# A change to a kernel

A Trainium2 kernel in raw Bass. Each change is traced through the code before it is run; then its result is given, and at the end why.

## The inputs

From the reference program:

~~~python
D_MODEL = 2048
BATCH = 1
SEQ = 256
DEPTH = 1
FOX_HEADS = 8
FOX_HEAD_DIM = 128
FOX_WIDTH = FOX_HEADS * FOX_HEAD_DIM
SWA_Q_HEADS = 16
SWA_KV_HEADS = 2
SWA_HEAD_DIM = 64
SWA_WIDTH = SWA_Q_HEADS * SWA_HEAD_DIM
SWA_KV_WIDTH = SWA_KV_HEADS * SWA_HEAD_DIM
WINDOW = 128
Q_BLOCK = 128
ROPE_THETA = 10000.0
PLE_DIM = 256
NORM_EPS = 1e-6
SPLIT_SIZES = (
    FOX_WIDTH,
    FOX_WIDTH,
    FOX_WIDTH,
    FOX_WIDTH,
    FOX_HEADS,
    SWA_WIDTH,
    SWA_KV_WIDTH,
    SWA_KV_WIDTH,
    SWA_WIDTH,
    D_MODEL,
    D_MODEL,
)
N_IN = sum(SPLIT_SIZES)
kernel_name = "fox_swa_sink_gated_hybrid"
_drawn_inputs = setup_inputs
def setup_inputs(seed: int = 0) -> dict:
    key = jax.random.key(seed)
    ks = jax.random.split(key, 16)
    f32 = jnp.float32
    x = jax.random.normal(ks[0], (BATCH, SEQ, D_MODEL), f32)
    p = jax.random.normal(ks[1], (DEPTH, BATCH, SEQ, PLE_DIM), f32)
    offset = jax.random.randint(ks[2], (BATCH, 1), 0, 1024, dtype=jnp.int32)
    positions = (offset + jnp.arange(SEQ, dtype=jnp.int32)[None, :]).astype(jnp.int32)
    pre_norm_g = 1.0 + 0.05 * jax.random.normal(ks[3], (DEPTH, D_MODEL), f32)
    w_in = jax.random.normal(ks[4], (DEPTH, D_MODEL, N_IN), f32) * D_MODEL ** -0.5
    b_forget = jax.random.uniform(ks[5], (DEPTH, FOX_HEADS), f32, 1.0, 4.0)
    sinks = 0.5 * jax.random.normal(ks[6], (DEPTH, SWA_Q_HEADS), f32)
    w_o_fox = jax.random.normal(ks[7], (DEPTH, FOX_WIDTH, D_MODEL), f32) * FOX_WIDTH ** -0.5
    w_o_swa = jax.random.normal(ks[8], (DEPTH, SWA_WIDTH, D_MODEL), f32) * SWA_WIDTH ** -0.5
    w_out = jax.random.normal(ks[9], (DEPTH, D_MODEL, D_MODEL), f32) * D_MODEL ** -0.5
    post_norm_g = 1.0 + 0.05 * jax.random.normal(ks[10], (DEPTH, D_MODEL), f32)
    w_ple = jax.random.normal(ks[11], (DEPTH, PLE_DIM, D_MODEL), f32) * PLE_DIM ** -0.5
    w_ple_gate = jax.random.normal(ks[12], (DEPTH, D_MODEL, D_MODEL), f32) * D_MODEL ** -0.5
    return {"x": x, "p": p, "positions": positions, "pre_norm_g": pre_norm_g, "w_in": w_in,
            "b_forget": b_forget, "sinks": sinks, "w_o_fox": w_o_fox, "w_o_swa": w_o_swa,
            "w_out": w_out, "post_norm_g": post_norm_g, "w_ple": w_ple, "w_ple_gate": w_ple_gate}
def setup_inputs(seed=0):
    import zlib
    import numpy as np
    out = dict(_drawn_inputs(seed))
    spreads = {}
    factors = {'sinks': 6.554}
    for name, (base, spread) in spreads.items():
        noise = np.random.default_rng([zlib.crc32(name.encode()), seed]).standard_normal(out[name].shape)
        drawn = base * np.exp(spread * noise) if base else spread * noise
        out[name] = __import__('jax').numpy.asarray(drawn.astype(out[name].dtype))
    for name, factor in factors.items():
        out[name] = (out[name] * factor).astype(out[name].dtype)
    return out
~~~

## The kernel

This version passes the check below. Parts that the changes do not touch are left out, as marked.

~~~python
from contextlib import ExitStack
import numpy as np
import concourse.bass as bass
from concourse import mybir
F32 = mybir.dt.float32
F32R = mybir.dt.float32r
I32 = mybir.dt.int32
ACT = mybir.ActivationFunctionType
ALU = mybir.AluOpType
AX = mybir.AxisListType
P = 128
D_MODEL, SEQ = 2048, 256
FOX_HEADS, FOX_DIM = 8, 128
FOX_WIDTH = FOX_HEADS * FOX_DIM
SWA_HEADS, SWA_KV, SWA_DIM = 16, 2, 64
SWA_WIDTH = SWA_HEADS * SWA_DIM
KV_WIDTH = SWA_KV * SWA_DIM
GROUP = SWA_HEADS // SWA_KV
PLE_DIM = 256
EPS = 1e-6
ROPE_THETA = 10000.0
HALF = SWA_DIM // 2
MASKED = -1e30
NT = SEQ // P
KT = D_MODEL // P
N = 512
UK = 2
RING = 4
NC = D_MODEL // N
UPC = KT // UK
UPO = FOX_WIDTH // P // UK
_SIZES = (FOX_WIDTH,) * 4 + (FOX_HEADS, SWA_WIDTH, KV_WIDTH, KV_WIDTH, SWA_WIDTH, D_MODEL, D_MODEL)
C_QA, C_KA, C_VA, C_ZA, C_F, C_QB, C_KB, C_VB, C_ZB, C_GA, C_GB = np.cumsum((0,) + _SIZES[:-1]).tolist()
KVF = 2 * KV_WIDTH + FOX_HEADS
CHUNKS = [("kvf", 0, C_KB), ("qb", 0, C_QB), ("qb", 1, C_QB + N), ("zb", 0, C_ZB), ("zb", 1, C_ZB + N)]
for _g in range(2):
    CHUNKS += [("qa", _g, C_QA + _g * N), ("ka", _g, C_KA + _g * N),
               ("va", _g, C_VA + _g * N), ("za", _g, C_ZA + _g * N)]
NCH = len(CHUNKS)
U_MIX = NCH * UPC
MIX_UNITS = 2 * UPC + 2 * UPO
E0, E1 = 1, NC - 1
U_E0 = U_MIX + NC * MIX_UNITS
U_OUT = U_E0 + E0
U_E1 = U_OUT + NC * UPC
U_GATE = U_E1 + E1
U_END = U_GATE + NC * UPC
G_MIX = NCH
G_E0 = G_MIX + 4 * NC
G_OUT = G_E0 + E0
G_E1 = G_OUT + NC
G_GATE = G_E1 + E1
HEADS = SWA_HEADS + FOX_HEADS
SCORES_AT = [5 * UPC + 2 * h for h in range(SWA_HEADS)] + [72, 76, 80, 84, 101, 103, 105, 107]
HEAD_AT = {u: h for h, u in enumerate(SCORES_AT)}
KVF_OUT = UPC + 3
DECAY_AT = KVF_OUT + 5
BIAS_AT = DECAY_AT + 8
T_USES = [(17, "kbT", 0), (22, "qbT", 0), (23, "qbT", 1), (30, "qbT", 2), (31, "qbT", 3), (33, "pT", 0),
          (49, "qaT", 0), (50, "qaT", 1), (57, "kaT", 0), (58, "kaT", 1),
          (81, "qaT", 2), (82, "qaT", 3), (89, "kaT", 2), (90, "kaT", 3)]
T_USES += [(u + 2, "probs", h) for h, u in enumerate(SCORES_AT)]
T_USES += [(SCORES_AT[2 * q + 1] + 5, "y", q) for q in range(SWA_HEADS // 2)]
T_USES += [(SCORES_AT[SWA_HEADS + q] + 5, "y", SWA_HEADS // 2 + q) for q in range(FOX_HEADS)]
T_USES.sort(key=lambda use: use[0])
T_INDEX = {use[1:]: i for i, use in enumerate(T_USES)}
T_AT = {}
for _u in T_USES:
    T_AT.setdefault(_u[0], []).append(_u[1:])
T_MIX = len(T_USES)
T_XN = T_MIX + 2 * NC
# ... lines 72 to 74 left out
ROUND = 12582912.0
PI_BELOW = 3.1415925
def build(nc, x, p, positions, pre_norm_g, w_in, b_forget, sinks, w_o_fox, w_o_swa, w_out, post_norm_g,
          w_ple, w_ple_gate, inv_freq, out):
    ctx = ExitStack()
    def sb(name, shape, dt=F32, stack=ctx):
        return stack.enter_context(nc.sbuf_tensor(name, shape, dt))
    def sem(name):
        return ctx.enter_context(nc.semaphore(name))
    with ctx:
        w_st = sb("w_st", [P, RING, UK, N])
        w_hi = sb("w_hi", [P, RING, UK, N], F32R)
        w_lo = sb("w_lo", [P, RING, UK, N], F32R)
        hT_hi = sb("hT_hi", [P, KT, SEQ], F32R)
        hT_lo = sb("hT_lo", [P, KT, SEQ], F32R)
# ... lines 90 to 104 left out
            x_new = sb("x_new", [P, NT, D_MODEL], stack=late)
        yT_hi = sb("yT_hi", [P, 16, SEQ], F32R)
        yT_lo = sb("yT_lo", [P, 16, SEQ], F32R)
        with ExitStack() as att:
# ... lines 109 to 128 left out
            inv_sb = sb("inv_sb", [P, HALF], stack=att)
            pos_i = sb("pos_i", [P, NT], I32, stack=att)
            pos_f = sb("pos_f", [P, NT], stack=att)
            bf_sb = sb("bf_sb", [P, FOX_HEADS], stack=att)
            sink_sb = sb("sink_sb", [P, SWA_HEADS], stack=att)
            fg = sb("fg", [P, 4, NT, FOX_HEADS], stack=att)
            log_f = sb("log_f", [P, NT, FOX_HEADS], stack=att)
            row = sb("row", [P, 6, HEADS, NT], stack=att)
        sg = sb("sg", [P, 2, NT, N])
        mT_hi = sb("mT_hi", [P, KT, SEQ], F32R)
        mT_lo = sb("mT_lo", [P, KT, SEQ], F32R)
        ple = sb("ple", [P, NT, D_MODEL])
        g2_sb = sb("g2_sb", [P, D_MODEL])
        decay_rows = probsT[0:FOX_HEADS, 0, :]
        acc = [ctx.enter_context(nc.psum_tensor(f"acc{i}", [P, NT, N], F32)) for i in range(2)]
        tp = [ctx.enter_context(nc.psum_tensor(f"tp{i}", [P, N], F32)) for i in range(2)]
        sc = ctx.enter_context(nc.psum_tensor("sc", [P, N], F32))
        ov = ctx.enter_context(nc.psum_tensor("ov", [P, N], F32))
        four = [tp[0], tp[1], sc, ov]
        w_loaded = [sem(f"w_loaded{i}") for i in range(RING)]
        f_loaded = sem("f_loaded")
        hi_ready, lo_ready, unit_done = sem("hi_ready"), sem("lo_ready"), sem("unit_done")
        acc_out = [sem("acc_out0"), sem("acc_out1")]
        t_done = sem("t_done")
        t_out = [sem("t_out0"), sem("t_out1")]
        x_loaded = [sem(f"x_loaded{i}") for i in range(UPC)]
        g1_loaded, pos_loaded, small_loaded, p_loaded = sem("g1_loaded"), sem("pos_loaded"), sem("small_loaded"), sem("p_loaded")
        late_loaded = [sem("x_res_loaded"), sem("g2_loaded")]
        ident_ready, masks_ready, const_ready = sem("ident_ready"), sem("masks_ready"), sem("const_ready")
        xT_done, hT_hi_ready, hT_ready = sem("xT_done"), sem("hT_hi_ready"), sem("hT_ready")
        sumsq_ready, ms_ready, pow_ready, r_ready = sem("sumsq_ready"), sem("ms_ready"), sem("pow_ready"), sem("r_ready")
        angle_step, angle_ready, trig_ready, nsin_ready = sem("angle_step"), sem("angle_ready"), sem("trig_ready"), sem("nsin_ready")
        k_raw, rope_step, rope_done = sem("k_raw"), sem("rope_step"), sem("rope_done")
        f_step, f_exp, f_one, f_ln, log_f_ready = sem("f_step"), sem("f_exp"), sem("f_one"), sem("f_ln"), sem("log_f_ready")
        decay_done, decay_copied, decay_stored = sem("decay_done"), sem("decay_copied"), sem("decay_stored")
        decay_spread, bias_ready = sem("decay_spread"), sem("bias_ready")
        hi_part = sem("hi_part")
        vb_ready = sem("vb_ready")
        z_tanh = sem("z_tanh")
        scores_done, row_max, neg_max, exp_done = sem("scores_done"), sem("row_max"), sem("neg_max"), sem("exp_done")
        den_ready, rec_ready, inv_ready = sem("den_ready"), sem("rec_ready"), sem("inv_ready")
        pv_done, y_ready = sem("pv_done"), sem("y_ready")
        merged_ready = sem("merged_ready")
        sq_ready = sem("sq_ready")
        ms2_step, pow2_ready, xn_ready = sem("ms2_step"), sem("pow2_ready"), sem("xn_ready")
        gate_step, result_ready = sem("gate_step"), sem("result_ready")
        stored = [sem("stored0"), sem("stored1")]
        decay_dram = nc.dram_tensor("decay_dram", (FOX_HEADS, 3 * P), F32, kind="Internal").ap()
        x_v = x.rearrange("b (t p) d -> p (b t) d", p=P)
        out_v = out.rearrange("b (t p) d -> p (b t) d", p=P)
        w_in_v = w_in.rearrange("a (k p) n -> p (a k) n", p=P)
        fox_v = w_o_fox.rearrange("a (k p) n -> p (a k) n", p=P)
        swa_v = w_o_swa.rearrange("a (k p) n -> p (a k) n", p=P)
        out_w = w_out.rearrange("a (k p) n -> p (a k) n", p=P)
        ple_w = w_ple.rearrange("a (k p) n -> p (a k) n", p=P)
        gate_w = w_ple_gate.rearrange("a (k p) n -> p (a k) n", p=P)
        def width(u):
            return KVF if isinstance(u, int) and u < UPC else N
        def t_bank(i):
            return tp[i % 2]
        def left(eng, g):
            eng.wait_ge(acc_out[g % 2], g // 2 + 1)
        def t_left(eng, i):
            eng.wait_ge(t_out[i % 2], i // 2 + 1)
        half_ready, exponents_ready = sem("half_ready"), sem("exponents_ready")
        block = ctx.enter_context(nc.Block())
        @block.sync
        def _(sp):
            def load(u, slot, view, k, cols):
                count = sp.lower_val(u - RING + 1)
                dma = sp.dma_start(w_st[:, slot, :, :], view[:, k:k + UK, cols])
                dma.wait_op(lo_ready, count, "sem-ge")
                dma.then_inc(w_loaded[slot], 16)
            for u in range(UPC):
                cols = slice(u * UK * P, (u + 1) * UK * P)
                sp.dma_start(x_in[:, :, cols], x_v[:, :, cols]).then_inc(x_loaded[u], 16)
                if u >= RING:
                    sp.wait_ge(lo_ready, u - RING + 1)
                s, k = u % RING, UK * u
                sp.dma_start(w_st[:, s, :, 0:2 * KV_WIDTH],
                             w_in_v[:, k:k + UK, C_KB:C_KB + 2 * KV_WIDTH]).then_inc(w_loaded[s], 16)
            for c in range(1, NCH):
                for j in range(UPC):
                    load(c * UPC + j, j % RING, w_in_v, UK * j, slice(CHUNKS[c][2], CHUNKS[c][2] + N))
            with sp.Fori(0, NC) as i:
                u = i * MIX_UNITS + U_MIX
                for j in range(UPC):
                    load(u + j, j % RING, w_in_v, UK * j, bass.ds(i * N + C_GA, N))
                for j in range(UPC):
                    load(u + (UPC + j), j % RING, w_in_v, UK * j, bass.ds(i * N + C_GB, N))
                for j in range(UPO):
                    load(u + (2 * UPC + j), j % RING, swa_v, UK * j, bass.ds(i * N, N))
                for j in range(UPO):
                    load(u + (2 * UPC + UPO + j), j % RING, fox_v, UK * j, bass.ds(i * N, N))
            for n in range(E0):
                load(U_E0 + n, (U_E0 + n) % RING, ple_w, 0, slice(n * N, (n + 1) * N))
            with sp.Fori(0, NC) as i:
                u = i * UPC + U_OUT
                for j in range(UPC):
                    load(u + j, (U_OUT + j) % RING, out_w, UK * j, bass.ds(i * N, N))
                    if j == UPC - 2:
                        sp.dma_start(x_res[:, :, bass.ds(i * N, N)], x_v[:, :, bass.ds(i * N, N)]).then_inc(late_loaded[0], 16)
                        sp.dma_start(g2_sb[:, bass.ds(i * N, N)],
                                     post_norm_g[0, bass.ds(i * N, N)].partition_broadcast(P)).then_inc(late_loaded[1], 16)
            for n in range(E1):
                load(U_E1 + n, (U_E1 + n) % RING, ple_w, 0, slice((E0 + n) * N, (E0 + n + 1) * N))
            with sp.Fori(0, NC) as i:
                u = i * UPC + U_GATE
                for j in range(UPC):
                    load(u + j, j % RING, gate_w, UK * j, bass.ds(i * N, N))
            sp.wait_ge(result_ready, NC)
            sp.dma_start(out_v[:, :, (NC - 1) * N:], sg[:, (NC - 1) % 2, :, :]).then_inc(stored[(NC - 1) % 2], 16)
            for s in stored:
                sp.wait_ge(s, 16 * NC // 2)
        @block.gpsimd
        def _(pool):
            pool.memset(ident[:, :], 0.0).then_inc(const_ready, 1)
            pool.wait_ge(const_ready, 1)
            pool.affine_select(out=ident[:, :], in_=ident[:, :], compare_op=ALU.not_equal, fill=1.0,
                               base=0, pattern=[[-1, P]], channel_multiplier=1).then_inc(ident_ready, 1)
            pool.dma_start(pos_i[:, :], positions).then_inc(pos_loaded, 16)
            pool.dma_start(inv_sb[:, :], inv_freq.partition_broadcast(P)).then_inc(pos_loaded, 16)
            pool.dma_start(bf_sb[:, :], b_forget[0].partition_broadcast(P)).then_inc(small_loaded, 16)
            pool.dma_start(sink_sb[:, :], sinks[0].partition_broadcast(P)).then_inc(small_loaded, 16)
            pool.memset(mask[:, :, :], 0.0)
            pool.memset(tri[:, :], -1.0).then_inc(const_ready, 1)
            pool.wait_ge(const_ready, 2)
            for m in range(2):
                for b in (0, 2):
                    v = mask[:, m, b * P:(b + 1) * P]
                    pool.affine_select(out=v, in_=v, compare_op=ALU.is_ge, fill=MASKED, base=0,
                                       pattern=[[-1, P]], channel_multiplier=1).then_inc(masks_ready, 1)
# ... lines 261 to 273 left out
            for c in range(3):
# ... lines 275 to 298 left out
                if c:
                    pool.tensor_tensor(rot[:, :, :], rtmp[:, :, :], rot[:, :, :], ALU.add).then_inc(rope_done, 1)
                else:
                    for kv in range(SWA_KV):
# ... lines 303 to 311 left out
        def _(act):
# ... lines 313 to 315 left out
            act.activation(rms[:, 1, :], half[:, :], ACT.Copy, scale=-1.0)
            act.activation(rms2[:, 1, :], half[:, :], ACT.Copy, scale=-1.0).then_inc(exponents_ready, 1)
            def w_high(u, slot, turn_):
                act.wait_ge(w_loaded[slot], turn_ * 16 + 16)
                if not isinstance(u, int) or u >= RING:
                    act.wait_ge(unit_done, u - RING + 1)
                w = N
                if width(u) == KVF:
                    w = 2 * KV_WIDTH
                    act.wait_ge(f_loaded, 16)
                    act.activation(w_hi[:, slot, :, w:KVF], w_f[:, UK * u:UK * (u + 1), :], ACT.Copy)
                act.activation(w_hi[:, slot, :, 0:w], w_st[:, slot, :, 0:w], ACT.Copy).then_inc(hi_ready, 1)
            def x_high(j):
                act.wait_ge(xT_done, j + 1)
                for k in range(2):
                    r_ = act.activation(hT_hi[:, 2 * j + k, :], four[j % 4][:, k * SEQ:(k + 1) * SEQ], ACT.Copy,
                                        scale=g1T[:, 2 * j + k:2 * j + k + 1])
                r_.then_inc(hT_hi_ready, 1)
            def evacuate(c):
                what, g, _ = CHUNKS[c]
                a = acc[c % 2]
                act.wait_ge(unit_done, UPC * (c + 1))
                if what == "kvf":
                    act.wait_ge(r_ready, 1)
# ... lines 340 to 366 left out
            def exps(h):
                act.wait_ge(neg_max, h + 1)
                b = probs[:, h % 2, :]
                for t, cols in ((0, slice(0, P)), (1, slice(P, 3 * P))):
                    r_ = act.activation(b[:, cols], b[:, cols], ACT.Exp, bias=row[:, 1, h, t:t + 1],
                                        accum_out=row[:, 2, h, t:t + 1])
                if h < SWA_HEADS:
                    r_ = act.activation(row[:, 3, h, :], row[:, 1, h, :], ACT.Exp, bias=sink_sb[:, h:h + 1])
                r_.then_inc(exp_done, 1)
            def copy_out(what, n):
# ... lines 377 to 387 left out
                else:
                    dst = {"kbT": kbT, "qbT": qbT, "qaT": qaT, "kaT": kaT}[what]
                    scale = SWA_DIM ** -0.5 if what == "qbT" else 1.0
                    act.activation(dst[:, 2 * n:2 * n + 2, :], src[:, :].rearrange("p (k s) -> p k s", s=SEQ),
                                   ACT.Copy, scale=scale).then_inc(t_out[i % 2], 1)
            def after(u):
                if u == UPC - 1:
# ... lines 395 to 404 left out
                if u == KVF_OUT + 1:
                    act.wait_ge(f_step, 3)
                    act.activation(fg[:, 2, :, :], fg[:, 1, :, :], ACT.Exp, scale=-1.0).then_inc(f_exp, 1)
                if u == KVF_OUT + 2:
                    act.wait_ge(f_one, 1)
                    act.activation(fg[:, 3, :, :], fg[:, 2, :, :], ACT.Ln).then_inc(f_ln, 1)
                if u == DECAY_AT:
                    act.wait_ge(decay_done, 1)
                    act.activation(decay_rows, sc[0:FOX_HEADS, 0:3 * P], ACT.Copy).then_inc(decay_copied, 1)
                if u == DECAY_AT + 1:
                    act.wait_ge(decay_copied, 1)
# ... lines 416 to 423 left out
            def gate_tanh(slot_g):
                for t in range(NT):
                    r_ = act.activation(sg[:, slot_g, t, :], acc[(G_MIX + slot_g) % 2][:, t, :], ACT.Tanh,
                                        scale=rms[:, 3, t:t + 1])
                r_.then_inc(acc_out[(G_MIX + slot_g) % 2], 1)
            def merged_high(i, s):
                n = T_MIX + s
                act.wait_ge(t_done, i * 2 + (n + 1))
                act.activation(mT_hi[:, bass.ds(i * 4 + 2 * s, 2), :] if not isinstance(i, int) else mT_hi[:, 4 * i + 2 * s:4 * i + 2 * s + 2, :],
                               t_bank(n)[:, :].rearrange("p (k s) -> p k s", s=SEQ), ACT.Copy, scale=0.5).then_inc(hi_part, 1)
            def mix(i):
                u = i * MIX_UNITS + U_MIX
                turn_ = i * (MIX_UNITS // RING) + (U_MIX // RING)
                for j in range(MIX_UNITS):
                    w_high(u + (j + RING), j % RING, turn_ + (j // RING + 1))
                    if isinstance(i, int):
                        after(u + j)
                    if not isinstance(i, int) and j == 1:
                        for s in range(2):
                            merged_high(i - 1, s)
                    if j in (UPC - 1, 2 * UPC - 1):
                        which = j // UPC
                        act.wait_ge(unit_done, u + (j + 1))
                        gate_tanh(which)
            for u in range(RING):
                if u == 0:
                    act.wait_ge(g1_loaded, 16)
                if u < 2:
                    x_high(u)
                w_high(u, u, 0)
            for u in range(U_MIX):
                if u < UPC - 2:
                    x_high(u + 2)
                w_high(u + RING, u % RING, u // RING + 1)
                after(u)
            mix(0)
            with act.Fori(1, NC) as i:
                mix(i)
            def last_tanh(n):
                g = G_GATE + n
                act.wait_ge(unit_done, U_GATE + UPC * (n + 1))
                if n >= 2:
                    act.wait_ge(stored[n % 2], 16 * (n // 2))
                act.activation(sg[:, n % 2, :, :], acc[g % 2][:, :, :], ACT.Tanh, scale=0.5).then_inc(acc_out[g % 2], 1)
            for u in range(U_E0, U_END):
                if u + RING < U_END:
                    w_high(u + RING, u % RING, u // RING + 1)
                if u < U_OUT or U_E1 <= u < U_GATE:
                    n = u - U_E0 if u < U_OUT else E0 + u - U_E1
                    g = G_E0 + n if n < E0 else G_E1 + n - E0
                    act.wait_ge(unit_done, u + 1)
                    act.activation(ple[:, :, n * N:(n + 1) * N], acc[g % 2][:, :, :], ACT.Copy, scale=0.5).then_inc(acc_out[g % 2], 1)
                if u == U_OUT - 1:
                    for s in range(2):
                        merged_high(NC - 1, s)
                if U_OUT <= u < U_E1 and (u - U_OUT) % UPC == UPC - 1:
                    n = (u - U_OUT) // UPC
                    act.wait_ge(unit_done, u + 1)
                    for t in range(NT):
                        act.activation(sg[:, 0, t, :], acc[(G_OUT + n) % 2][:, t, :], ACT.Square,
                                       accum_out=sumsq2[:, n, t:t + 1]).then_inc(sq_ready, 1)
                if U_GATE - 2 <= u < U_GATE + UPC - 2:
                    j = u - U_GATE + 2
                    i = T_XN + j
                    act.wait_ge(t_done, i + 1)
                    act.activation(hT_hi[:, 2 * j:2 * j + 2, :], t_bank(i)[:, :].rearrange("p (k s) -> p k s", s=SEQ),
                                   ACT.Copy).then_inc(hi_part, 1)
                if u >= U_GATE and (u - U_GATE) % UPC == UPC - 1:
                    last_tanh((u - U_GATE) // UPC)
                if u >= U_GATE + UPC and (u - U_GATE) % UPC == 1:
                    n = (u - U_GATE) // UPC - 1
                    act.wait_ge(result_ready, n + 1)
                    act.dma_start(out_v[:, :, n * N:(n + 1) * N], sg[:, n % 2, :, :]).then_inc(stored[n % 2], 16)
        @block.vector
        def _(dve):
            dve.memset(half[:, :], 0.5).then_inc(half_ready, 1)
            def angles():
                dve.wait_ge(pos_loaded, 32)
                dve.tensor_copy(pos_f[:, :], pos_i[:, :]).then_inc(angle_step, 1)
                dve.wait_ge(angle_step, 1)
                for t in range(NT):
                    for a in range(2):
                        r_ = dve.tensor_scalar(ang[:, a, t, :], inv_sb[:, :], pos_f[:, t:t + 1], None, ALU.mult)
                r_.then_inc(angle_step, 1)
                dve.wait_ge(angle_step, 2)
                for a in range(2):
                    r_ = dve.tensor_scalar(turn[:, a, :, :], ang[:, a, :, :], 1.0 / (2.0 * np.pi), 0.25 * a,
                                           ALU.mult, ALU.add)
                r_.then_inc(angle_step, 1)
                dve.wait_ge(angle_step, 3)
                dve.tensor_scalar(turn[:, :, :, :], turn[:, :, :, :], ROUND, -ROUND, ALU.add, ALU.add).then_inc(angle_step, 1)
                for n, part in enumerate((TWO_PI_1, TWO_PI_2, TWO_PI_3)):
                    dve.wait_ge(angle_step, 4 + n)
                    dve.scalar_tensor_tensor(out=ang[:, :, :, :], in0=turn[:, :, :, :], scalar=-part, in1=ang[:, :, :, :],
                                             op0=ALU.mult, op1=ALU.add).then_inc(angle_step, 1)
                dve.wait_ge(angle_step, 7)
                dve.tensor_scalar(ang[:, 1, :, :], ang[:, 1, :, :], 0.5 * np.pi, None, ALU.add).then_inc(angle_step, 1)
                dve.wait_ge(angle_step, 8)
                dve.tensor_scalar(ang[:, :, :, :], ang[:, :, :, :], PI_BELOW, -PI_BELOW, ALU.min, ALU.max).then_inc(angle_ready, 1)
            def w_low(u, slot):
                dve.wait_ge(hi_ready, u + 1)
                w = N
                if width(u) == KVF:
                    w = 2 * KV_WIDTH
                    dve.tensor_tensor(w_lo[:, slot, :, w:KVF], w_f[:, UK * u:UK * (u + 1), :],
                                      w_hi[:, slot, :, w:KVF].bitcast(F32), ALU.subtract)
                dve.tensor_tensor(w_lo[:, slot, :, 0:w], w_st[:, slot, :, 0:w], w_hi[:, slot, :, 0:w].bitcast(F32),
                                  ALU.subtract).then_inc(lo_ready, 1)
            def x_low(j):
                dve.wait_ge(hT_hi_ready, j + 1)
                for k in range(2):
                    kk = 2 * j + k
                    r_ = dve.scalar_tensor_tensor(out=hT_lo[:, kk, :], in0=four[j % 4][:, k * SEQ:(k + 1) * SEQ],
                                                  scalar=g1T[:, kk:kk + 1], in1=hT_hi[:, kk, :].bitcast(F32),
                                                  op0=ALU.mult, op1=ALU.subtract)
                r_.then_inc(hT_ready, 1)
            def split_low(dst_lo, dst_hi, n_hi, i, scale=1.0):
                dve.wait_ge(hi_part, n_hi)
                w = dst_hi.shape[1] * SEQ
                dve.scalar_tensor_tensor(out=dst_lo, in0=t_bank(i)[:, 0:w].rearrange("p (k s) -> p k s", s=SEQ), scalar=scale,
                                         in1=dst_hi.bitcast(F32), op0=ALU.mult, op1=ALU.subtract).then_inc(t_out[i % 2], 1)
            def silu(c):
                what, g, _ = CHUNKS[c]
                n = [i for i, x_ in enumerate(CHUNKS) if x_[0] in ("zb", "za")].index(c)
                v = (szb if what == "zb" else sza)[:, :, g * N:(g + 1) * N]
                dve.wait_ge(z_tanh, n + 1)
                dve.scalar_tensor_tensor(out=v, in0=v, scalar=1.0, in1=acc[c % 2][:, :, :], op0=ALU.add,
                                         op1=ALU.mult).then_inc(acc_out[c % 2], 1)
            def softmax_max(h):
                dve.wait_ge(scores_done, h + 1)
# ... lines 554 to 561 left out
                if h < SWA_HEADS:
                    dve.tensor_scalar(row[:, 1, h, :], row[:, 0, h, :], sink_sb[:, h:h + 1], -1.0, ALU.max,
                                      ALU.mult).then_inc(neg_max, 1)
                else:
                    dve.tensor_scalar(row[:, 1, h, :], row[:, 0, h, :], -1.0, None, ALU.mult).then_inc(neg_max, 1)
            def denominators(h):
                dve.wait_ge(exp_done, h + 1)
                which = 2
                if h < SWA_HEADS:
                    dve.tensor_tensor(row[:, 4, h, :], row[:, 2, h, :], row[:, 3, h, :], ALU.add).then_inc(den_ready, 1)
                    dve.wait_ge(den_ready, h + 1)
                    which = 4
                dve.reciprocal(row[:, 5, h, :], row[:, which, h, :]).then_inc(rec_ready, 1)
                dve.wait_ge(rec_ready, h + 1)
                dve.tensor_tensor(row[:, 5, h, :], row[:, 5, h, :], rms[:, 3, :], ALU.mult).then_inc(inv_ready, 1)
            def gated_values(h):
                fox = h >= SWA_HEADS
# ... lines 579 to 594 left out
            def after(u):
                if u == UPC - 2:
                    angles()
                if u == UPC:
                    dve.wait_ge(trig_ready, 1)
                    dve.tensor_scalar(trig[:, 2, :, :], trig[:, 0, :, :], -1.0, None, ALU.mult).then_inc(nsin_ready, 1)
                if u == UPC + 1:
                    dve.wait_ge(sumsq_ready, 2)
                    dve.tensor_scalar(rms[:, 0, :], sumsq[:, :], 1.0 / D_MODEL, EPS, ALU.mult, ALU.add).then_inc(ms_ready, 1)
                if u == UPC + 2:
                    dve.wait_ge(pow_ready, 1)
                    dve.tensor_scalar(rms[:, 3, :], rms[:, 2, :], 0.5, None, ALU.mult)
                    dve.tensor_scalar(rms[:, 4, :], rms[:, 2, :], FOX_DIM ** -0.5, None, ALU.mult).then_inc(r_ready, 1)
                if u == KVF_OUT:
                    left(dve, 0)
# ... lines 610 to 613 left out
                    dve.wait_ge(f_step, 1)
                    dve.tensor_scalar(fg[:, 1, :, :], fg[:, 0, :, :], -1.0, None, ALU.mult).then_inc(f_step, 1)
                    dve.wait_ge(f_step, 2)
                    dve.tensor_tensor(fg[:, 1, :, :], fg[:, 0, :, :], fg[:, 1, :, :], ALU.max).then_inc(f_step, 1)
                    dve.tensor_scalar(log_f[:, :, :], fg[:, 0, :, :], 0.0, None, ALU.min).then_inc(f_step, 1)
                if u == KVF_OUT + 1:
                    dve.wait_ge(f_exp, 1)
                    dve.tensor_scalar(fg[:, 2, :, :], fg[:, 2, :, :], 1.0, None, ALU.add).then_inc(f_one, 1)
                if u == KVF_OUT + 3:
                    dve.wait_ge(f_ln, 1)
                    dve.wait_ge(f_step, 4)
                    dve.tensor_tensor(log_f[:, :, :], log_f[:, :, :], fg[:, 3, :, :], ALU.subtract).then_inc(log_f_ready, 1)
                if u == BIAS_AT:
                    dve.wait_ge(decay_spread, 16)
                    dve.wait_ge(masks_ready, 7)
                    dve.tensor_tensor(bias[:, :, :], bias[:, :, :], mask[:, 0:1, :].to_broadcast([P, FOX_HEADS, 3 * P]),
                                      ALU.add).then_inc(bias_ready, 1)
                if u in HEAD_AT:
                    softmax_max(HEAD_AT[u])
# ... lines 633 to 643 left out
            def merged_low(i, s):
                n = T_MIX + s
                if isinstance(i, int):
                    lo, hi = (m[:, 4 * i + 2 * s:4 * i + 2 * s + 2, :] for m in (mT_lo, mT_hi))
                else:
                    lo, hi = (m[:, bass.ds(i * 4 + 2 * s, 2), :] for m in (mT_lo, mT_hi))
                split_low(lo, hi, i * 2 + (len(splits) + s + 1), n, 0.5)
            def mix(i):
                u = i * MIX_UNITS + U_MIX
                for j in range(MIX_UNITS):
                    for g, last in ((1, 2 * UPC + UPO - 1), (0, MIX_UNITS - 1)):
                        if j == last:
                            n = (G_MIX + g) // 2 + 1
                            dve.wait_ge(unit_done, u + (j + 1))
                            dve.wait_ge(acc_out[(G_MIX + g) % 2], i * 2 + n)
                            bank = (G_MIX + 3 - g) % 2
                            dve.scalar_tensor_tensor(out=sg[:, g, :, :], in0=sg[:, g, :, :], scalar=1.0, in1=acc[bank][:, :, :],
                                                     op0=ALU.add, op1=ALU.mult).then_inc(acc_out[bank], 1)
                    if j == MIX_UNITS - 1:
                        for g in (2, 3):
                            dve.wait_ge(acc_out[(G_MIX + g) % 2], i * 2 + ((G_MIX + g) // 2 + 1))
                        for s in range(2):
                            half = slice(s * N // 2, (s + 1) * N // 2)
                            dve.tensor_tensor(sg[:, 0, :, half], sg[:, 0, :, half], sg[:, 1, :, half],
                                              ALU.add).then_inc(merged_ready, 1)
                    w_low(u + (j + RING), j % RING)
                    if isinstance(i, int):
# ... lines 671 to 686 left out
            def x_piece(j):
                cols = slice(2 * P * j, 2 * P * (j + 1))
                for t in range(NT):
                    r_ = dve.scalar_tensor_tensor(out=x_new[:, t, cols], in0=x_new[:, t, cols], scalar=rms2[:, 2, t:t + 1],
                                                  in1=x_res[:, t, cols], op0=ALU.mult, op1=ALU.add)
                r_.then_inc(xn_ready, 1)
            for u in range(U_E0, U_END):
                if u + RING < U_END:
                    w_low(u + RING, u % RING)
                if u == U_OUT - 1:
                    for s in range(2):
                        merged_low(NC - 1, s)
                if U_OUT <= u < U_E1 and (u - U_OUT) % UPC == UPC - 1:
                    n = (u - U_OUT) // UPC
                    g = G_OUT + n
                    dve.wait_ge(late_loaded[1], 16 * (n + 1))
                    for t in range(NT):
                        dve.wait_ge(sq_ready, NT * n + t + 1)
                        r_ = dve.tensor_tensor(x_new[:, t, n * N:(n + 1) * N], acc[g % 2][:, t, :], g2_sb[:, n * N:(n + 1) * N],
                                               ALU.mult)
                    r_.then_inc(acc_out[g % 2], 1)
                if u == U_E1 - 1:
                    dve.tensor_reduce(rms2[:, 0, :], sumsq2[:, :, :].rearrange("p n t -> p t n"), AX.X, ALU.add).then_inc(ms2_step, 1)
                    dve.wait_ge(ms2_step, 1)
                    dve.tensor_scalar(rms2[:, 0, :], rms2[:, 0, :], 1.0 / D_MODEL, EPS, ALU.mult, ALU.add).then_inc(ms2_step, 1)
                    dve.wait_ge(pow2_ready, 1)
                    dve.wait_ge(late_loaded[0], 16 * NC)
                    left(dve, G_OUT + NC - 2)
                    left(dve, G_OUT + NC - 1)
                    x_piece(0)
                    x_piece(1)
                if U_GATE - 2 <= u < U_GATE + UPC - 2:
                    j = u - U_GATE + 2
                    i = T_XN + j
                    split_low(hT_lo[:, 2 * j:2 * j + 2, :], hT_hi[:, 2 * j:2 * j + 2, :],
                              len(splits) + 2 * NC + j + 1, i)
                if U_GATE - 3 <= u < U_GATE + UPC - 5:
                    x_piece(u - U_GATE + 5)
                if u >= U_GATE and (u - U_GATE) % UPC == UPC - 1:
                    n = (u - U_GATE) // UPC
                    cols = slice(n * N, (n + 1) * N)
                    v = sg[:, n % 2, :, :]
                    left(dve, G_GATE + n)
                    left(dve, G_GATE - 2)
                    left(dve, G_GATE - 1)
                    dve.scalar_tensor_tensor(out=v, in0=v, scalar=1.0, in1=ple[:, :, cols], op0=ALU.add,
                                             op1=ALU.mult).then_inc(gate_step, 1)
                    dve.wait_ge(gate_step, n + 1)
                    dve.tensor_tensor(v, v, x_new[:, :, cols], ALU.add).then_inc(result_ready, 1)
        @block.tensor
        def _(pe):
            def x_transposes(j):
                if j >= 4:
                    pe.wait_ge(hT_ready, j - 3)
                pe.wait_ge(x_loaded[j], 16)
                for k in range(2):
                    for t in range(NT):
                        r_ = pe.transpose(four[j % 4][:, (2 * k + t) * P:(2 * k + t + 1) * P],
                                          x_in[:, t, (2 * j + k) * P:(2 * j + k + 1) * P], ident[:, :])
                r_.then_inc(xT_done, 1)
            def unit(u, slot, bank, lhs_hi, lhs_lo, k0, first, last, w=N):
                pe.wait_ge(lo_ready, u + 1)
                for k in range(UK):
                    for t in range(NT):
                        hi = lhs_hi[:, k0 + k, t * P:(t + 1) * P]
                        lo = lhs_lo[:, k0 + k, t * P:(t + 1) * P]
                        o = bank[:, t, 0:w]
                        pe.matmul(o, hi, w_hi[:, slot, k, 0:w], start=(first and k == 0), stop=False)
                        pe.matmul(o, hi, w_lo[:, slot, k, 0:w], start=False, stop=False)
                        r_ = pe.matmul(o, lo, w_hi[:, slot, k, 0:w], start=False, stop=(last and k == UK - 1))
                r_.then_inc(unit_done, 1)
            def transposes(what, n):
                i = T_INDEX[(what, n)]
# ... lines 760 to 780 left out
            def decay():
                pe.wait_ge(log_f_ready, 1)
                pe.wait_ge(masks_ready, 7)
                pe.matmul(sc[0:FOX_HEADS, 0:3 * P], log_f[:, 0, :], tri[:, :], start=True, stop=False)
                pe.matmul(sc[0:FOX_HEADS, 2 * P:3 * P], log_f[:, 1, :], tri[:, 0:P], start=False,
                          stop=True).then_inc(decay_done, 1)
            def scores(h):
# ... lines 788 to 804 left out
                pe.matmul(sc[:, 0:P], q[:, 0:P], k[:, 0:P], start=True, stop=True)
                pe.matmul(sc[:, P:3 * P], q[:, P:SEQ], k, start=True, stop=True).then_inc(scores_done, 1)
            def values(h):
                d = SWA_DIM if h < SWA_HEADS else FOX_DIM
# ... lines 809 to 818 left out
                pe.matmul(ov[:, d:2 * d], pT[:, P:2 * P], v[:, 0, c:c + d], start=True, stop=False)
                pe.matmul(ov[:, d:2 * d], pT[:, 2 * P:3 * P], v[:, 1, c:c + d], start=False, stop=True).then_inc(pv_done, 1)
            def after(u):
                if u < UPC - 2:
                    x_transposes(u + 2)
                if u == DECAY_AT:
                    decay()
                if u - 3 in HEAD_AT:
                    values(HEAD_AT[u - 3])
                if u in HEAD_AT:
                    scores(HEAD_AT[u])
                for use in T_AT.get(u, ()):
                    transposes(*use)
            def group_start(g_slot, uses):
                pe.wait_ge(acc_out[g_slot], uses)
# ... lines 834 to 844 left out
            def merged_transposes(i):
                for s in range(2):
                    pe.wait_ge(merged_ready, i * 2 + (s + 1))
                    n = T_MIX + s
                    pe.wait_ge(t_out[n % 2], i + n // 2)
                    for k in range(2):
                        for t in range(NT):
                            r_ = pe.transpose(t_bank(n)[:, (2 * k + t) * P:(2 * k + t + 1) * P],
                                              sg[:, 0, t, (2 * s + k) * P:(2 * s + k + 1) * P], ident[:, :])
                    r_.then_inc(t_done, 1)
# ... lines 855 to 877 left out
            merged_transposes(NC - 1)
            with pe.Fori(0, NC // 2) as i:
                for half in range(2):
                    u = i * (2 * UPC) + (U_OUT + half * UPC)
                    g = G_OUT + half
                    group_start(g % 2, i + g // 2)
                    for j in range(UPC):
                        if half == 0 and j == UPC - 2:
                            for n in (T_XN - 2, T_XN - 1):
                                t_left(pe, n)
                        unit(u + j, (U_OUT + j) % RING, acc[g % 2], mT_hi, mT_lo, UK * j, j == 0, j == UPC - 1)
            def x_new_transposes(j):
                i = T_XN + j
                pe.wait_ge(xn_ready, j + 1)
                pe.wait_ge(t_out[i % 2], i // 2)
                for k in range(2):
                    for t in range(NT):
                        r_ = pe.transpose(t_bank(i)[:, (2 * k + t) * P:(2 * k + t + 1) * P],
                                          x_new[:, t, (2 * j + k) * P:(2 * j + k + 1) * P], ident[:, :])
                r_.then_inc(t_done, 1)
            for n in range(E1):
                group_start((G_E1 + n) % 2, (G_E1 + n) // 2)
                unit(U_E1 + n, (U_E1 + n) % RING, acc[(G_E1 + n) % 2], pT_hi, pT_lo, 0, True, True)
                if U_E1 + n >= U_GATE - 2:
                    x_new_transposes(U_E1 + n - U_GATE + 2)
            group_start(G_GATE % 2, G_GATE // 2)
            for j in range(UPC):
                t_left(pe, T_XN + j)
                unit(U_GATE + j, j % RING, acc[G_GATE % 2], hT_hi, hT_lo, UK * j, j == 0, j == UPC - 1)
                if j + 2 < UPC:
                    x_new_transposes(j + 2)
            for n in range(1, NC):
                g = G_GATE + n
                group_start(g % 2, g // 2)
                for j in range(UPC):
                    unit(U_GATE + n * UPC + j, j % RING, acc[g % 2], hT_hi, hT_lo, UK * j, j == 0, j == UPC - 1)
_INS = ["x", "p", "positions", "pre_norm_g", "w_in", "b_forget", "sinks", "w_o_fox", "w_o_swa", "w_out",
        "post_norm_g", "w_ple", "w_ple_gate"]
def kernel(**inputs):
    import concourse.bacc as bacc
    from concourse.bass_utils import run_bass_kernel_spmd
    nc = bacc.Bacc("TRN2", target_bir_lowering=False, num_devices=1)
    arrays = {f"in_{n}": np.ascontiguousarray(inputs[n]) for n in _INS}
    for n in ("in_positions", "in_pre_norm_g"):
        arrays[n] = np.ascontiguousarray(arrays[n].reshape(-1, P).T)
    arrays["in_inv_freq"] = np.float32(ROPE_THETA) ** (-np.arange(HALF, dtype=np.float32) / np.float32(HALF))
    args = [nc.dram_tensor(n, a.shape, mybir.dt.from_np(a.dtype), kind="ExternalInput").ap() for n, a in arrays.items()]
    out = nc.dram_tensor("out_y", (1, SEQ, D_MODEL), F32, kind="ExternalOutput").ap()
    build(nc, *args, out)
    r = run_bass_kernel_spmd(nc, [arrays], core_ids=[0])
    return r.results[0]["out_y"]
~~~

## The check

Each version is built for the chip and then run in the instruction-level simulator with its race detector on. The run must end, and the outputs must be finite and agree with the reference within bounds. A version can fail by a data race, a semaphore race, a deadlock, NaN or inf, wrong values, a read of memory that it has not written, or a refusal by the build. The simulator fills memory that was never written with NaN and refuses most reads of bytes that still belong to an earlier tile.

## Change 1, to the kernel above

~~~diff
--- before.py
+++ after.py
@@ -45,6 +45,7 @@
 U_E1 = U_OUT + NC * UPC
 U_GATE = U_E1 + E1
 U_END = U_GATE + NC * UPC
+LAST_PIECES = ((0, slice(0, N)), (1, slice(0, N // 2)), (1, slice(N // 2, N)))
 G_MIX = NCH
 G_E0 = G_MIX + 4 * NC
 G_OUT = G_E0 + E0
@@ -172,6 +173,7 @@
         sq_ready = sem("sq_ready")
         ms2_step, pow2_ready, xn_ready = sem("ms2_step"), sem("pow2_ready"), sem("xn_ready")
         gate_step, result_ready = sem("gate_step"), sem("result_ready")
+        piece_done, piece_tanh = sem("piece_done"), sem("piece_tanh")
         stored = [sem("stored0"), sem("stored1")]
         decay_dram = nc.dram_tensor("decay_dram", (FOX_HEADS, 3 * P), F32, kind="Internal").ap()
         x_v = x.rearrange("b (t p) d -> p (b t) d", p=P)
@@ -236,10 +238,12 @@
                 u = i * UPC + U_GATE
                 for j in range(UPC):
                     load(u + j, j % RING, gate_w, UK * j, bass.ds(i * N, N))
-            sp.wait_ge(result_ready, NC)
-            sp.dma_start(out_v[:, :, (NC - 1) * N:], sg[:, (NC - 1) % 2, :, :]).then_inc(stored[(NC - 1) % 2], 16)
-            for s in stored:
-                sp.wait_ge(s, 16 * NC // 2)
+            n = NC - 1
+            for i, (t, cols) in enumerate(LAST_PIECES):
+                sp.wait_ge(result_ready, n + i + 1)
+                sp.dma_start(out_v[:, t, n * N + cols.start:n * N + cols.stop], sg[:, n % 2, t, cols]).then_inc(stored[n % 2], 16)
+            sp.wait_ge(stored[0], 16 * (NC // 2))
+            sp.wait_ge(stored[1], 16 * (NC // 2 - 1 + len(LAST_PIECES)))
         @block.gpsimd
         def _(pool):
             pool.memset(ident[:, :], 0.0).then_inc(const_ready, 1)
@@ -465,6 +469,13 @@
                 if n >= 2:
                     act.wait_ge(stored[n % 2], 16 * (n // 2))
                 act.activation(sg[:, n % 2, :, :], acc[g % 2][:, :, :], ACT.Tanh, scale=0.5).then_inc(acc_out[g % 2], 1)
+            def last_tanh_pieces():
+                n = NC - 1
+                act.wait_ge(stored[n % 2], 16 * (n // 2))
+                for i, (t, cols) in enumerate(LAST_PIECES):
+                    act.wait_ge(piece_done, i + 1)
+                    act.activation(sg[:, n % 2, t, cols], acc[(G_GATE + n) % 2][:, t, cols], ACT.Tanh,
+                                   scale=0.5).then_inc(piece_tanh, 1)
             for u in range(U_E0, U_END):
                 if u + RING < U_END:
                     w_high(u + RING, u % RING, u // RING + 1)
@@ -488,12 +499,13 @@
                     act.wait_ge(t_done, i + 1)
                     act.activation(hT_hi[:, 2 * j:2 * j + 2, :], t_bank(i)[:, :].rearrange("p (k s) -> p k s", s=SEQ),
                                    ACT.Copy).then_inc(hi_part, 1)
-                if u >= U_GATE and (u - U_GATE) % UPC == UPC - 1:
+                if u >= U_GATE and (u - U_GATE) % UPC == UPC - 1 and u < U_END - 1:
                     last_tanh((u - U_GATE) // UPC)
                 if u >= U_GATE + UPC and (u - U_GATE) % UPC == 1:
                     n = (u - U_GATE) // UPC - 1
                     act.wait_ge(result_ready, n + 1)
                     act.dma_start(out_v[:, :, n * N:(n + 1) * N], sg[:, n % 2, :, :]).then_inc(stored[n % 2], 16)
+            last_tanh_pieces()
         @block.vector
         def _(dve):
             dve.memset(half[:, :], 0.5).then_inc(half_ready, 1)
@@ -722,7 +734,7 @@
                               len(splits) + 2 * NC + j + 1, i)
                 if U_GATE - 3 <= u < U_GATE + UPC - 5:
                     x_piece(u - U_GATE + 5)
-                if u >= U_GATE and (u - U_GATE) % UPC == UPC - 1:
+                if u >= U_GATE and (u - U_GATE) % UPC == UPC - 1 and u < U_END - 1:
                     n = (u - U_GATE) // UPC
                     cols = slice(n * N, (n + 1) * N)
                     v = sg[:, n % 2, :, :]
@@ -733,6 +745,15 @@
                                              op1=ALU.mult).then_inc(gate_step, 1)
                     dve.wait_ge(gate_step, n + 1)
                     dve.tensor_tensor(v, v, x_new[:, :, cols], ALU.add).then_inc(result_ready, 1)
+            n = NC - 1
+            for i, (t, cols) in enumerate(LAST_PIECES):
+                v = sg[:, n % 2, t, cols]
+                there = slice(n * N + cols.start, n * N + cols.stop)
+                dve.wait_ge(piece_tanh, i + 1)
+                dve.scalar_tensor_tensor(out=v, in0=v, scalar=1.0, in1=ple[:, t, there], op0=ALU.add,
+                                         op1=ALU.mult).then_inc(gate_step, 1)
+                dve.wait_ge(gate_step, n + i + 1)
+                dve.tensor_tensor(v, v, x_new[:, t, there], ALU.add).then_inc(result_ready, 1)
         @block.tensor
         def _(pe):
             def x_transposes(j):
@@ -909,8 +930,21 @@
             for n in range(1, NC):
                 g = G_GATE + n
                 group_start(g % 2, g // 2)
-                for j in range(UPC):
+                for j in range(UPC if n < NC - 1 else UPC - RING):
                     unit(U_GATE + n * UPC + j, j % RING, acc[g % 2], hT_hi, hT_lo, UK * j, j == 0, j == UPC - 1)
+            for i, (t, cols) in enumerate(LAST_PIECES):
+                for j in range(UPC - RING, UPC):
+                    if i == 0:
+                        pe.wait_ge(lo_ready, U_END - UPC + j + 1)
+                    for k in range(UK):
+                        hi = hT_hi[:, UK * j + k, t * P:(t + 1) * P]
+                        lo = hT_lo[:, UK * j + k, t * P:(t + 1) * P]
+                        o = acc[g % 2][:, t, cols]
+                        pe.matmul(o, hi, w_hi[:, j % RING, k, cols], start=False, stop=False)
+                        pe.matmul(o, hi, w_lo[:, j % RING, k, cols], start=False, stop=False)
+                        r_ = pe.matmul(o, lo, w_hi[:, j % RING, k, cols], start=False,
+                                       stop=(cols.stop == N and j == UPC - 1 and k == UK - 1))
+                r_.then_inc(piece_done, 1)
 _INS = ["x", "p", "positions", "pre_norm_g", "w_in", "b_forget", "sinks", "w_o_fox", "w_o_swa", "w_out",
         "post_norm_g", "w_ple", "w_ple_gate"]
 def kernel(**inputs):
~~~

### Trace

1. The diff, hunk by hunk.
   - `LAST_PIECES`: three pieces, (t=0, cols 0:512), (t=1, 0:256), (t=1, 256:512).
   - New semaphores `piece_done` and `piece_tanh`.
   - SP tail: three stores from `sg[:, 1]` on `stored[1]`, with new final waits.
   - ACT: `last_tanh_pieces` reads `acc[0]` and writes `sg[:, 1]`. The old `last_tanh` is skipped at u = U_END-1.
   - DVE: the old block is skipped at u = U_END-1. A piece loop runs over `sg`, `ple` and `x_new`.
   - PE: the last group runs 4 whole units, then the last 4 units piece by piece into `acc[g % 2]`.

2. Constants. NC=4, UPC=8, RING=4, NCH=13, U_MIX=104, MIX_UNITS=24, U_E0=200, U_OUT=201, U_E1=233, U_GATE=236, U_END=268. G_MIX=13, G_E0=29, G_OUT=30, G_E1=34, G_GATE=37. The last group has n=3, g=40, accumulator `acc[0]`. `group_start(0, 20)` is unchanged.

3. `unit_done` count. Does removing four units starve a waiter? PE calls `unit` for n=1 and n=2 in full, and for n=3 with j=0..3 (u = 260..263), so `unit_done` ends at 264. The highest wait in `w_high` is at u=267: `act.wait_ge(unit_done, u - RING + 1)` = 264, which is met. `last_tanh(3)` would have needed 268, but the guard `u < U_END - 1` skips it. No other printed wait in the tail exceeds 264. There is no hang here.

4. Weights for the pieces. For i=0, j=4..7, `pe.wait_ge(lo_ready, U_END - UPC + j + 1)` gives 265, 266, 267, 268. Units 264..267 sit in slots 0..3, which equals `j % RING`. DVE's `w_low(267, 3)` raises `lo_ready` to 268, and it follows `hi_ready` 268. Pieces 1 and 2 re-read the same four slots. Could they be overwritten? The SP gate loop ends at unit 267 and nothing loads after it, so the slots stay put.

5. Accumulation arithmetic. Unit 260 (j=0, k=0) issues start=True at full width 512 for both t. All piece matmuls use start=False on columns whose bits are already set, so they add. Piece 0 adds 4*2*3 = 24 matmuls for t=0. Pieces 1 and 2 add 24 each on the two halves of t=1. Every column gets all 16 k values, with `UK * j + k` covering 8..15. Stop is true at the end of piece 0 and at the end of piece 2. Piece 1 ends with stop=False. The Trainium skill says that last_mm has no observable effect on hardware and that hardware allows a synchronised read of a partial sum, so values on hardware are not hurt by the flag. `hT_hi` and `hT_lo` were complete from n=0.

6. Operands. Moving width is 512 or 256, in F32R as before. The output `acc[0][:, t, cols]` lies within one 2 KiB bank. The ACT input is PSUM fp32 and its output is SBUF. The DVE operands are all SBUF at partition 0. All are legal.

7. `stored[1]` counts. ACT's stores are issued at u=245 (n=0), 253 (n=1) and 261 (n=2). `stored[1]` holds 16 after n=1 and `stored[0]` holds 32 after n=0 and n=2. ACT waits for `stored[1]` >= 16*(3//2) = 16. Can SP's stores meet that wait instead? The first SP store waits for `result_ready` 4, which follows `piece_tanh` 1, which follows the ACT wait on the in-order queue, so it cannot. The three stores take `stored[1]` to 64. SP waits for 16*(2-1+3) = 64 and for `stored[0]` >= 32. Only full totals are awaited, so both close.

8. `result_ready` and `gate_step`. DVE brings each to 3 for n=0..2. The piece loop waits for `gate_step` 4, 5, 6 after its own increments and raises `result_ready` to 4, 5, 6. SP waits for n+i+1 = 4, 5, 6. These match.

9. SBUF ordering. The `sg[:, 1]` pieces are disjoint: (0, 0:512), (1, 0:256), (1, 256:512). ACT writes piece i+1 while DVE works on piece i and SP stores an older one, with no shared bytes. DVE waits for `piece_tanh` i+1 before reading its piece. `ple[:, t, 1536:2048]` was written by ACT for g=36, and DVE passed `left(dve, G_GATE - 1)` in the n=0 epilogue. `x_new` comes from DVE's own `x_piece`, and that data was later consumed by PE and re-read by DVE at n=0..2 well afterwards.

10. PSUM banks. `acc[0]` is `[P, NT, N]` fp32, and N fp32 values are 2048 bytes, so t=0 is one bank and t=1 is the next. How do pieces map? Piece 0 is the first bank, and pieces 1 and 2 are both in the second.
   - Piece 0: PE raises `piece_done` to 1 and goes on to write the t=1 bank. ACT reads the t=0 bank. Different banks, clean.
   - Piece 1: PE raises `piece_done` to 2 and continues at once to piece 2. The only wait in the loop is `if i == 0: pe.wait_ge(lo_ready, ...)`, so i=2 has none.
   - ACT passes `act.wait_ge(piece_done, 2)` and reads `acc[0][:, 1, 0:256]` while PE writes `acc[0][:, 1, 256:512]`.

11. Is the overlap of step 10 separated by anything? The bytes are disjoint, but the Trainium skill's PSUM page states that a TensorE write and a ScalarE read in one bank × quadrant at once raise PSUM_COLLISION even at disjoint columns, and it asks for guarding by bank. All 128 partitions are used on both sides, so all four quadrants coincide. `piece_tanh` is awaited by DVE only; PE never waits for it.

12. Does timing hide it? Piece 2 is 24 matmuls of 256 columns, over 2 µs even at one column per cycle at 2.4 GHz. ACT's piece-0 tanh over 512 columns takes roughly 0.6 µs and starts while PE runs the 24 matmuls of piece 1. ACT is therefore idle at `piece_done` 2 and its read falls inside piece 2. The earlier form waited for `unit_done` U_END, after all writes to both banks. The printed output-projection code also keeps same-bank readers apart: DVE's `sq_ready` wait per t follows ACT's Square on that bank.

13. Weighing. Counts, slots, accumulation arithmetic and SBUF traffic all close. A fault remains: ACT's tanh of piece 1 against PE's matmuls of piece 2 in the t=1 bank of `acc[0]`, unordered and overlapping on the expected schedule. It comes before any output comparison. The forecast is a PSUM bank conflict, reported as a data race. The remaining doubt is whether the detector goes by bank or by bytes.

Verdict before the run: it fails with a data race (chance of passing: 15 in 100).

### Result

The version failed with a data race.

~~~text
PsumBankConflict: PSUM bank conflict (core 0): Activation READ(acc0) and the earlier PE WRITE(acc0) both use PSUM bank 1, partitions 0-31, and nothing orders them: the earlier instruction is PE instruction #3597 and engine Activation is only synchronized with PE instructions through #3594.
Prior Instruction I-6358 :  PE Matmult out=[dt.float32@acc0_set+768:[[1024, 128], [1, 256]]] in=[dt.float32r@w_hi_set+256:[[4096, 128], [1, 256]], dt.float32r@hT_lo_set+2176:[[4096, 128], [1, 128]]] start_tensor_calc=False stop_tensor_calc=False tile_size=(128, 128) tile_position=(0, 0) 
Current Instruction I-1742 : ACT Activation wait:S[piece_done]>=2 out=[dt.float32@sg_set+1536:[[2048, 128], [1, 256]]] in=[dt.float32@acc0_set+512:[[1024, 128], [1, 256]], 0, 0.5, 0] func=ActivationFunctionType.Tanh  update:S[piece_tanh]++1
~~~

## Trying a fix

Step 10 found it: the Activation reads `acc0+512` (t=1, columns 0:256) after `piece_done>=2`, synchronized through PE #3594, while PE #3597 writes `acc0+768`, piece 2 of that bank. Both t=1 reads must wait for count 3; a PE wait would stall the matmuls.

~~~diff
--- before.py
+++ after.py
@@ -474,5 +474,5 @@
                 act.wait_ge(stored[n % 2], 16 * (n // 2))
                 for i, (t, cols) in enumerate(LAST_PIECES):
-                    act.wait_ge(piece_done, i + 1)
+                    act.wait_ge(piece_done, max(i + 1, t * len(LAST_PIECES)))
                     act.activation(sg[:, n % 2, t, cols], acc[(G_GATE + n) % 2][:, t, cols], ACT.Tanh,
                                    scale=0.5).then_inc(piece_tanh, 1)
~~~

The waits become 1, 3 and 3. Piece 0 still reads the t=0 bank while PE fills the t=1 bank, and no t=1 read starts before PE's last write. PE waits for nothing from the pieces, so no cycle arises. Columns 0:256 of t=1 never get their own stop, but `decay()` leaves columns of `sc` the same way and passes. The remaining risk is a fault in the three stores or counts that the early stop hid. Chance of passing: 93 in 100.

The patched version passed the check.

The run confirms the wait counts 1, 3 and 3 in the simulator; the patched version was not run on a chip. The patch cures the fault, but the tanh of piece 1 no longer overlaps the matmuls of piece 2. "Both t=1 reads must wait for count 3" is too strong for the bank conflict alone: a PE wait for `piece_tanh` 2 before piece 2 would order that pair too. The overlap across the two banks and the three stores stay.

## Why change 1 failed

The deciding rule is on the PSUM page of the Trainium skill: two engines are kept apart by bank and quadrant, even at disjoint columns. Before the change, the last tanh waited for `unit_done` at `U_END`, after every write to both banks of `acc[0]`.

On a chip, overlapping accesses would do harm: the same page gives `PSUM_COLLISION`, status 1004 and mostly wrong data for the reader. The kernel was not run on a chip.

The trace in hindsight. The forecast was right. Step 10 decided it by mapping pieces 1 and 2 to the same bank and finding no wait on PE. Step 11 added the rule on disjoint columns.

One reason in step 9 is false, though its conclusion holds: DVE at n=0..2 reads `x_new` columns 0:1536, not the 1536:2048 that the pieces read. Those columns are ordered by `pe.wait_ge(xn_ready, j + 1)` in `x_new_transposes`, which comes before `piece_done` and `piece_tanh`.

Recounted: 4 units * 2 k * 3 = 24 matmuls per piece; `unit_done` ends at 264, which the wait at u=267 needs; `stored[1]` reaches 64; `result_ready` reaches 6. The patched version leaves these counts as they were, and its run ended.

Step 12's timing is an estimate, but the message needs only the missing order. The result settles the doubt in step 13: the detector goes by bank, not by bytes.

To carry over. When a finished accumulation is split into column pieces so that ScalarE or VectorE can read one while TensorE writes the next, check whether the two pieces share a PSUM bank and a quadrant of it. Where they do, to cure the bank conflict either TensorE waits for the reader or the reader waits for TensorE's last write there. Disjoint columns of one bank are not enough.
